# A change to a kernel

A Trainium2 kernel in Tile. Each change is traced through the code before it is run; then its result is given, and at the end why.

## The inputs

From the reference program:

~~~python
D_MODEL = 1024
BATCH = 1
SEQ = 512
DEPTH = 2
D_BRANCH = 512
D_MIX = 3 * D_BRANCH
A_HEADS = 4
A_QK_DIM = 64
A_V_DIM = 2 * A_QK_DIM
A_QK_COLS = A_HEADS * 2 * A_QK_DIM
A_V_COLS = A_HEADS * A_V_DIM
B_HEADS = 4
B_QK_DIM = 64
B_V_DIM = 128
B_QK_COLS = B_HEADS * B_QK_DIM
B_V_COLS = B_HEADS * B_V_DIM
RET_CHUNK = 128
ROPE_BASE = 10000.0
C_GROUPS = 4
C_GROUP_DIM = D_BRANCH // C_GROUPS
POOL_WINDOWS = (2, 4, 8, 16)
NUM_BUCKETS = 32
MAX_DISTANCE = 128
Q_BLOCK = 128
EPS = 1e-6
COLUMN_SIZES = (A_QK_COLS, A_QK_COLS, A_V_COLS, D_BRANCH,
                B_QK_COLS, B_QK_COLS, B_V_COLS, D_BRANCH,
                D_BRANCH, D_BRANCH)
D_IN = 2 * A_QK_COLS + A_V_COLS + 2 * B_QK_COLS + B_V_COLS + 4 * D_BRANCH
kernel_name = "hybrid_diffattn_retention_pool_encoder"
_drawn_inputs = setup_inputs
def setup_inputs(seed: int = 0) -> dict:
    key = jax.random.key(seed)
    ks = jax.random.split(key, 11)
    x = jax.random.normal(ks[0], (BATCH, SEQ, D_MODEL), jnp.float32)
    norm_w = 1.0 + 0.05 * jax.random.normal(ks[1], (DEPTH, D_MODEL), jnp.float32)
    w_in = jax.random.normal(ks[2], (DEPTH, D_MODEL, D_IN), jnp.float32) * D_MODEL ** -0.5
    diff_lambda = 0.1 * jax.random.normal(ks[3], (DEPTH, 4, A_QK_DIM), jnp.float32)
    diff_subln_w = 1.0 + 0.05 * jax.random.normal(ks[4], (DEPTH, A_V_DIM), jnp.float32)
    e = jnp.stack([5.0 + jnp.arange(B_HEADS, dtype=jnp.float32),
                   5.5 + jnp.arange(B_HEADS, dtype=jnp.float32)])
    ret_decay_logit = (jnp.log(jnp.power(2.0, e) - 1.0)[None]
                       + 0.05 * jax.random.normal(ks[5], (DEPTH, 2, B_HEADS), jnp.float32))
    pool_w = jax.random.normal(ks[6], (DEPTH, C_GROUPS, C_GROUP_DIM, C_GROUP_DIM), jnp.float32) * C_GROUP_DIM ** -0.5
    pool_scale = 0.5 + 0.1 * jax.random.normal(ks[7], (DEPTH, D_BRANCH), jnp.float32)
    w_out = jax.random.normal(ks[8], (DEPTH, D_MIX, D_MODEL), jnp.float32) * D_MIX ** -0.5
    rel_bias = 0.1 * jax.random.normal(ks[9], (NUM_BUCKETS, A_HEADS), jnp.float32)
    final_norm_w = 1.0 + 0.05 * jax.random.normal(ks[10], (D_MODEL,), jnp.float32)
    return {'x': x, 'norm_w': norm_w, 'w_in': w_in, 'diff_lambda': diff_lambda,
            'diff_subln_w': diff_subln_w, 'ret_decay_logit': ret_decay_logit,
            'pool_w': pool_w, 'pool_scale': pool_scale, 'w_out': w_out,
            'rel_bias': rel_bias, 'final_norm_w': final_norm_w}
def setup_inputs(seed=0):
    import zlib
    import numpy as np
    out = dict(_drawn_inputs(seed))
    spreads = {}
    factors = {'diff_lambda': 4.214, 'diff_subln_w': 3.336}
    for name, (base, spread) in spreads.items():
        noise = np.random.default_rng([zlib.crc32(name.encode()), seed]).standard_normal(out[name].shape)
        drawn = base * np.exp(spread * noise) if base else spread * noise
        out[name] = __import__('jax').numpy.asarray(drawn.astype(out[name].dtype))
    for name, factor in factors.items():
        out[name] = (out[name] * factor).astype(out[name].dtype)
    return out
~~~

## The kernel

This version passes the check below.

~~~python
import math
from contextlib import ExitStack
import numpy as np
import concourse.bass as bass
import concourse.tile as tile
from concourse import mybir
from concourse._compat import with_exitstack
from concourse.masks import make_identity
F32 = mybir.dt.float32
F32R = mybir.dt.float32r
AF = mybir.ActivationFunctionType
ALU = mybir.AluOpType
AX = mybir.AxisListType
P = 128
S = 512
D = 1024
KD = D // P
NT = S // P
DEPTH = 2
EPS = 1e-6
WINDOWS = (2, 4, 8, 16)
AQ, AK, AV, AG, BQ, BK, BV, BG, CU, CG = 0, 512, 1024, 1536, 2048, 2304, 2560, 3072, 3584, 4096
WBUFS = 5
PADL = 8
UW = PADL + S + 8
ORDER = "bv bqk0 bqk1 bg0 B0 cu0 cg0 bg1 B1 Cy0 cu1 cg1 bg2 B2 Cy1 cu2 cg2 bg3 B3 Cy2 cu3 cg3 qk0 av ag0 qk1 ag1 A0 Cy3 oC0 oC1 Am0 qk2 ag2 A1 Am1 qk3 ag3 A2 Am2 A3 oB0 oB1 oP0 oP1 Am3 oQ0 oQ1".split()
HIGH = {"A": 400, "Am": 400, "B": 0}
@with_exitstack
def trunk(ctx: ExitStack, tc: tile.TileContext, ins: dict, out: bass.AP):
    nc = tc.nc
    x_d = ins["x"][0]
    w_in, w_out = ins["w_in"], ins["w_out"]
    pool = ctx.enter_context(tc.tile_pool(name="sb", bufs=1))
    psum = ctx.enter_context(tc.tile_pool(name="ps", bufs=1, space=bass.MemoryType.PSUM))
    dram = ctx.enter_context(tc.tile_pool(name="dr", bufs=1, space=bass.MemoryType.DRAM))
    def sb(tag, shape, bufs=1, dt=F32, name=None):
        return pool.tile(list(shape), dt, tag=tag, bufs=bufs, name=name or tag)
    def bank(tag, bufs):
        return psum.tile([P, S], F32, tag=tag, bufs=bufs, name=tag)
    def pj():
        return bank("pj", 3)
    def lgp():
        return bank("lg", 2)
    def tpp():
        return bank("tp", 2)
    def ovp():
        return bank("ov", 1)
    def soft():
        return sb("soft", [P, S], 4)
    def ttile(shape=(P, 1024), dt=F32):
        return sb("T", shape, 4, dt)
    def mixed(tag):
        return sb(tag, [P, 2, S], 4, F32R)
    xt = [sb(f"x{t}", [P, D]) for t in range(NT)]
    def load_bcast(row):
        t = sb("wbc", [P, D])
        nc.sync.dma_start(t, row.partition_broadcast(P))
        return t
    nc.sync.dma_start(xt[0], x_d[0:P, :])
    nw = load_bcast(ins["norm_w"][0])
    ident = sb("ident", [P, P])
    make_identity(nc, ident)
    neghalf = sb("neghalf", [P, 4])
    nc.vector.memset(neghalf, -0.5)
    def g_cols(l, c):
        return [w_in[l, :, c:c + P].rearrange("(k p) c -> p k c", p=P)]
    def g_tok(l, c):
        return [w_in[l, g * 256:(g + 1) * 256, c:c + 512].rearrange("(k p) c -> p k c", p=P) for g in range(4)]
    def g_out(l, e0, half):
        return [w_out[l, e0 + g * 256:e0 + (g + 1) * 256, half * 512:(half + 1) * 512]
                .rearrange("(k p) c -> p k c", p=P) for g in range(2)]
    def unit_granules(l, u):
        if u in ("bv", "av"):
            return g_tok(l, BV if u == "bv" else AV)
        kind, i = u[:-1], int(u[-1])
        if kind in ("bg", "ag", "cu", "cg"):
            return g_cols(l, {"bg": BG, "ag": AG, "cu": CU, "cg": CG}[kind] + i * P)
        if kind == "bqk":
            return g_cols(l, BQ + i * P) + g_cols(l, BK + i * P)
        if kind == "qk":
            return g_cols(l, AQ + i * P) + g_cols(l, AK + i * P)
        if kind in ("oA", "oB", "oC"):
            return g_out(l, {"oA": 0, "oB": 512, "oC": 1024}[kind], i)
        if kind in ("oP", "oQ"):
            return g_out(l, 0, i)[0 if kind == "oP" else 1:][:1]
        return []
    granules = [g for l in range(DEPTH) for u in ORDER for g in unit_granules(l, u)]
    wt = []
    wstate = [0]
    def emit_granule():
        src = granules[len(wt)]
        shp = [P, src.shape[1], src.shape[2]]
        raw = sb("wraw", shp, 2)
        nc.sync.dma_start(raw, src)
        hi = sb("wh", shp, WBUFS, F32R)
        nc.scalar.copy(hi, raw)
        lo = sb("wl", shp, WBUFS, F32R)
        nc.vector.tensor_tensor(lo, raw, hi.bitcast(F32), op=ALU.subtract)
        wt.append((hi, lo))
    def take(n):
        i = wstate[0]
        wstate[0] += n
        while len(wt) < min(i + WBUFS, len(granules)):
            emit_granule()
        return wt[i:i + n]
    DUP = nc.gpsimd
    def split(dh, dl, src):
        nc.scalar.copy(dh, src)
        nc.vector.tensor_tensor(dl, src, dh.bitcast(F32), op=ALU.subtract)
    def rms_rows(t, wb, dst):
        st = sb("st", [P, 2], 4)
        nc.scalar.activation(dst, xt[t], AF.Square, accum_out=st[:, 0:1])
        nc.vector.tensor_scalar(st[:, 0:1], st[:, 0:1], 1.0 / D, EPS, op0=ALU.mult, op1=ALU.add)
        nc.gpsimd.tensor_tensor(st[:, 1:2], st[:, 0:1], neghalf[:, 0:1], op=ALU.pow)
        nc.vector.scalar_tensor_tensor(dst, xt[t], st[:, 1:2], wb, op0=ALU.mult, op1=ALU.mult)
    def transpose4(src, step=None):
        tp = tpp()
        for j in range(4):
            blk = src[:, j::4] if step else src[:, j * P:(j + 1) * P]
            nc.tensor.transpose(tp[:, j * P:(j + 1) * P], blk, ident)
        return tp.rearrange("p (j c) -> p j c", j=4)
    def norm_tile(t, wb, hh, hl):
        xs = ttile()
        rms_rows(t, wb, xs)
        for b in range(2):
            tv = transpose4(xs[:, b * 512:(b + 1) * 512])
            split(hh[:, b * 4:b * 4 + 4, t * P:(t + 1) * P], hl[:, b * 4:b * 4 + 4, t * P:(t + 1) * P], tv)
    def mm3(ps, lh, ll, rh, rl, first, last):
        nc.tensor.matmul(ps, lh, rh, start=first, stop=False)
        nc.tensor.matmul(ps, lh, rl, start=False, stop=False)
        nc.tensor.matmul(ps, ll, rh, start=False, stop=last)
    def mm_stacked(ps, qk, m, cols):
        nc.tensor.matmul(ps, qk[:, m, cols], qk[:, 2 + 2 * m, :], start=True, stop=False)
        nc.tensor.matmul(ps, qk[:, m, cols], qk[:, 3 + 2 * m, :], start=False, stop=True)
    def proj_tok(ps, gs, hh, hl, t):
        for k in range(KD):
            wh, wl = gs[k // 2]
            mm3(ps, hh[:, k, t * P:(t + 1) * P], hl[:, k, t * P:(t + 1) * P],
                wh[:, k % 2, :], wl[:, k % 2, :], k == 0, k == KD - 1)
    def proj_T(hh, hl):
        (wh, wl), = take(1)
        ps = pj()
        for k in range(KD):
            mm3(ps, wh[:, k, :], wl[:, k, :], hh[:, k, :], hl[:, k, :], k == 0, k == KD - 1)
        return ps
    def gate(hh, hl):
        ps = proj_T(hh, hl)
        g = sb("gate", [P, S], 2)
        nc.scalar.activation(g, ps, AF.Tanh, scale=0.5)
        nc.vector.scalar_tensor_tensor(g, g, 1.0, ps, op0=ALU.add, op1=ALU.mult)
        return g
    def stack_halves(dst, slots, src, scale, dup):
        for m in range(2):
            a, b = slice(64 * m, 64 * m + 64), slice(64 - 64 * m, P - 64 * m)
            s0 = slots + (2 * m if dup else m)
            hi = dst[a, s0, :]
            lo = dst[a, s0 + 1, :] if dup else dst[b, s0, :]
            if scale is None:
                split(hi, lo, src[a, :])
            else:
                nc.scalar.activation(hi, src[a, :], AF.Copy, scale=scale)
                nc.vector.scalar_tensor_tensor(lo, src[a, :], scale, hi.bitcast(F32), op0=ALU.mult, op1=ALU.subtract)
            if dup:
                DUP.tensor_copy(dst[b, s0:s0 + 2, :], dst[a, s0:s0 + 2, :].bitcast(F32))
    def headnorm(ov, scale, g):
        o = sb("hn", [P, S], 1)
        nc.scalar.copy(o, ov)
        og = sb("og", [P, S], 1)
        nc.vector.scalar_tensor_tensor(og, ov, scale, g, op0=ALU.mult, op1=ALU.mult)
        tv = transpose4(o, step=4)
        st = sb("st4", [P, 8], 2)
        for j in range(4):
            nc.scalar.activation(o[:, j * P:(j + 1) * P], tv[:, j, :], AF.Square, accum_out=st[:, j:j + 1])
        nc.vector.tensor_scalar(st[:, 0:4], st[:, 0:4], 1.0 / P, EPS, op0=ALU.mult, op1=ALU.add)
        nc.gpsimd.tensor_tensor(st[:, 4:8], st[:, 0:4], neghalf, op=ALU.pow)
        row = dram.tile([S], F32, tag="row", bufs=4, name="row")
        nc.sync.dma_start(row.rearrange("(p j) -> p j", j=4), st[:, 4:8])
        rb = o
        nc.sync.dma_start(rb, row.partition_broadcast(P))
        nc.vector.tensor_tensor(og, og, rb, op=ALU.mult)
        return og
    def out_half(ms, half, after=None):
        ne = len(ms)
        gs = take(ne // 2)
        for t in range(NT):
            ps = pj()
            for e in range(ne):
                wh, wl = gs[e // 2]
                mm3(ps, ms[e][:, 0, t * P:(t + 1) * P], ms[e][:, 1, t * P:(t + 1) * P],
                    wh[:, e % 2, :], wl[:, e % 2, :], e == 0, e == ne - 1)
            xs = xt[t][:, half * 512:(half + 1) * 512]
            nc.vector.tensor_tensor(xs, xs, ps, op=ALU.add)
            if after is not None:
                after(t)
    lam_t = [sb(f"lam{l}", [P, 1]) for l in range(DEPTH)]
    cols = sb("cols", [P, 10])
    gdram = dram.tile([4, 1024], F32, tag="gd", name="gd")
    ddram = dram.tile([8, 1024], F32, tag="dd", name="dd")
    edge = sb("edge", [P, 26])
    cosT = sb("cos", [P, S])
    sinT = sb("sin", [P, S])
    def small_tables():
        for q in range(4):
            nc.sync.dma_start(cosT[32 * q:32 * q + 32, :], ins["c_cos"])
            nc.sync.dma_start(sinT[32 * q:32 * q + 32, :], ins["c_sin"][q % 2])
        dec = sb("dec", [8, 16])
        z = dec[:, 0:2]
        for l in range(DEPTH):
            for d in range(2):
                nc.sync.dma_start(dec[4 * l:4 * l + 4, d:d + 1], ins["ret_decay_logit"][l, d].unsqueeze(1))
        az = dec[:, 2:4]
        nc.vector.tensor_scalar(az, z, -1.0, None, op0=ALU.mult)
        nc.vector.tensor_tensor(az, az, z, op=ALU.max)
        y = dec[:, 4:6]
        nc.scalar.activation(y, az, AF.Exp, scale=-1.0)
        s = dec[:, 6:8]
        nc.vector.tensor_scalar(s, y, 2.0, None, op0=ALU.add)
        nc.vector.reciprocal(s, s)
        nc.vector.tensor_tensor(s, s, y, op=ALU.mult)
        s2 = dec[:, 8:10]
        nc.vector.tensor_tensor(s2, s, s, op=ALU.mult)
        acc = dec[:, 10:12]
        nc.vector.memset(acc, 1.0 / 21.0)
        for k in range(9, -1, -1):
            nc.vector.tensor_tensor(acc, acc, s2, op=ALU.mult)
            nc.vector.tensor_scalar(acc, acc, 1.0 / (2 * k + 1), None, op0=ALU.add)
        nc.vector.tensor_tensor(acc, acc, s, op=ALU.mult)
        lg = dec[:, 12:14]
        nc.vector.tensor_scalar(lg, z, 0.0, None, op0=ALU.min)
        nc.vector.scalar_tensor_tensor(lg, acc, -2.0, lg, op0=ALU.mult, op1=ALU.add)
        nb = dec[:, 14:15]
        nc.vector.tensor_scalar(nb, lg[:, 1:2], -1.0, None, op0=ALU.mult)
        dist = ttile()
        nc.sync.dma_start(dist[0:8, :], ins["c_dist"].partition_broadcast(8))
        arg = ttile()
        nc.vector.tensor_scalar(arg[0:8, :], dist[0:8, :], lg[:, 0:1], None, op0=ALU.mult)
        nc.vector.scalar_tensor_tensor(arg[0:8, :], dist[0:8, :], nb, arg[0:8, :], op0=ALU.mult, op1=ALU.min)
        nc.scalar.activation(arg[0:8, :], arg[0:8, :], AF.Exp)
        nc.sync.dma_start(ddram, arg[0:8, :])
        rows = soft()
        nc.sync.dma_start(rows[0:2, 0:P], ins["diff_subln_w"])
        nc.sync.dma_start(rows[2:10, 0:P], ins["pool_scale"].rearrange("l (g c) -> (l g) c", c=P))
        tp = tpp()
        nc.tensor.transpose(tp[:, 0:10], rows[0:10, 0:P], ident[0:10, 0:10])
        for l in range(DEPTH):
            lam_init = 0.8 - 0.6 * math.exp(-0.3 * l)
            nc.vector.tensor_scalar(cols[:, l:l + 1], tp[:, l:l + 1], 0.5 * (1.0 - lam_init), None, op0=ALU.mult)
        nc.vector.tensor_scalar(cols[:, 2:10], tp[:, 2:10], 0.5, None, op0=ALU.mult)
        nc.sync.dma_start(edge, ins["c_edge"].partition_broadcast(P))
        oh = ttile()
        nc.sync.dma_start(oh[0:32, :], ins["c_onehot"])
        rb = sb("rb", [32, 4])
        nc.sync.dma_start(rb, ins["rel_bias"])
        gsb = ttile()
        for i in range(2):
            ps = lgp()
            nc.tensor.matmul(ps[0:4, :], rb, oh[0:32, i * 512:(i + 1) * 512], start=True, stop=True)
            nc.vector.tensor_copy(gsb[0:4, i * 512:(i + 1) * 512], ps[0:4, :])
        nc.sync.dma_start(gdram, gsb[0:4, :])
        dl = soft()
        nc.sync.dma_start(dl, ins["diff_lambda"].rearrange("l a d -> (l a d)").partition_broadcast(P))
        dv = dl.rearrange("p (l a b d) -> p l a b d", l=2, a=2, b=2)
        pr = soft()[:, 0:256].rearrange("p (l a d) -> p l a d", l=2, a=2)
        nc.vector.tensor_tensor(pr, dv[:, :, :, 0, :], dv[:, :, :, 1, :], op=ALU.mult)
        ls = sb("ls", [P, 4])
        nc.vector.tensor_reduce(ls, pr.rearrange("p l a d -> p (l a) d"), axis=AX.X, op=ALU.add)
        nc.scalar.activation(ls, ls, AF.Exp)
        for l in range(DEPTH):
            lam_init = 0.8 - 0.6 * math.exp(-0.3 * l)
            nc.vector.tensor_tensor(lam_t[l], ls[:, 2 * l:2 * l + 1], ls[:, 2 * l + 1:2 * l + 2], op=ALU.subtract)
            nc.vector.tensor_scalar(lam_t[l], lam_t[l], lam_init, None, op0=ALU.add)
    def toeplitz(src, row):
        t = sb("wide", [P, 896], 1)
        nc.sync.dma_start(t, bass.AP(src.tensor, src[row:row + 1, :].offset, [[1, P], [1, 896]]))
        return t
    def toep_tile(t, i):
        return t[:, i * P:i * P + S][:, ::-1]
    class Layer:
        def __init__(self, l):
            self.l = l
            self.hh, self.hl = sb("hh", [P, KD, S], 1, F32R), sb("hl", [P, KD, S], 1, F32R)
            self.gates, self.qk, self.og = {}, {}, {}
            self.mix = {"A": {}, "B": {}, "C": {}}
        def norm(self, t, wb):
            norm_tile(t, wb, self.hh, self.hl)
        def values(self):
            self.vh, self.vl = sb("vh", [P, NT, 512], 1, F32R), sb("vl", [P, NT, 512], 1, F32R)
            gs = take(4)
            for t in range(NT):
                ps = pj()
                proj_tok(ps, gs, self.hh, self.hl, t)
                split(self.vh[:, t, :], self.vl[:, t, :], ps)
        def to_mixed(self, branch, h, og):
            m = mixed("mB" if branch == "B" else "mAC")
            split(m[:, 0, :], m[:, 1, :], og)
            self.mix[branch][h] = m
        def gate(self, key):
            self.gates[key] = gate(self.hh, self.hl)
        def rotated(self):
            ps = proj_T(self.hh, self.hl)
            sw = soft()
            for q in range(4):
                a, b = 32 * q, 32 * (q ^ 1)
                nc.scalar.copy(sw[a:a + 32, :], ps[b:b + 32, :])
            r = soft()
            nc.vector.tensor_tensor(r, ps, cosT, op=ALU.mult)
            nc.vector.tensor_tensor(sw, sw, sinT, op=ALU.mult)
            nc.vector.tensor_tensor(r, r, sw, op=ALU.add)
            return r
        def b_qk(self, pr):
            t = sb("qk", [P, 6, S], 2, F32R)
            stack_halves(t, 0, self.rotated(), None, False)
            stack_halves(t, 2, self.rotated(), None, True)
            self.qk["B", pr] = t
        def b_head(self, h):
            dt_ = toeplitz(ddram, 4 * self.l + h)
            qk = self.qk["B", h // 2]
            ov = ovp()
            for m in range(NT):
                lg = lgp()
                ms = slice(m * P, (m + 1) * P)
                s0 = 2 + 2 * (h % 2)
                nc.tensor.matmul(lg, qk[:, s0, ms], qk[:, h % 2, :], start=True, stop=False)
                nc.tensor.matmul(lg, qk[:, s0 + 1, ms], qk[:, h % 2, :], start=False, stop=True)
                s = soft()
                nc.vector.scalar_tensor_tensor(s, lg, 0.125, toep_tile(dt_, m), op0=ALU.mult, op1=ALU.mult)
                it = ttile([P, 2, S], F32R)
                split(it[:, 0, :], it[:, 1, :], s)
                mm3(ov, self.vh[:, m, h * P:(h + 1) * P], self.vl[:, m, h * P:(h + 1) * P],
                    it[:, 0, :], it[:, 1, :], m == 0, m == NT - 1)
            self.to_mixed("B", h, headnorm(ov, 0.5, self.gates["bg", h]))
        def a_qk(self, h):
            t = sb("qk", [P, 6, S], 2, F32R)
            stack_halves(t, 0, proj_T(self.hh, self.hl), 0.125, False)
            stack_halves(t, 2, proj_T(self.hh, self.hl), None, True)
            self.qk["A", h] = t
        def a_head(self, h):
            qk = self.qk["A", h]
            bt = toeplitz(gdram, h)
            ov = ovp()
            for half in range(2):
                ah, al = ttile([P, NT, 256], F32R), ttile([P, NT, 256], F32R)
                for i2 in range(2):
                    i = half * 2 + i2
                    st = sb("sm", [P, 8], 4)
                    e = []
                    for mp in range(2):
                        lg = lgp()
                        mm_stacked(lg, qk, mp, slice(i * P, (i + 1) * P))
                        s = soft()
                        nc.vector.tensor_tensor_reduce(s, lg, toep_tile(bt, i), scale=1.0, scalar=-3e38,
                                                       op0=ALU.add, op1=ALU.max, accum_out=st[:, mp:mp + 1])
                        nc.vector.tensor_scalar(st[:, 2 + mp:3 + mp], st[:, mp:mp + 1], -1.0, None, op0=ALU.mult)
                        nc.scalar.activation(s, s, AF.Exp, bias=st[:, 2 + mp:3 + mp], accum_out=st[:, 4 + mp:5 + mp])
                        e.append(s)
                    nc.vector.reciprocal(st[:, 6:8], st[:, 4:6])
                    nc.vector.tensor_tensor(st[:, 7:8], st[:, 7:8], lam_t[self.l], op=ALU.mult)
                    nc.scalar.activation(e[1], e[1], AF.Copy, scale=st[:, 7:8])
                    nc.vector.scalar_tensor_tensor(e[0], e[0], st[:, 6:7], e[1], op0=ALU.mult, op1=ALU.subtract)
                    tv = transpose4(e[0])
                    split(ah[:, :, i2 * P:(i2 + 1) * P], al[:, :, i2 * P:(i2 + 1) * P], tv)
                for kt in range(NT):
                    mm3(ov[:, half * 256:(half + 1) * 256], self.vh[:, kt, h * P:(h + 1) * P],
                        self.vl[:, kt, h * P:(h + 1) * P], ah[:, kt, :], al[:, kt, :], kt == 0, kt == NT - 1)
            self.og[h] = headnorm(ov, cols[:, self.l:self.l + 1], self.gates["ag", h])
        def c_pool(self, gi):
            if gi == 0:
                pw = sb("wraw", [P, 8, P], 2)[:, 0:4, :]
                nc.sync.dma_start(pw, ins["pool_w"][self.l].rearrange("g c d -> c g d"))
                self.pwh, self.pwl = sb("pwh", [P, 4, P], 1, F32R), sb("pwl", [P, 4, P], 1, F32R)
                split(self.pwh, self.pwl, pw)
            w = WINDOWS[gi]
            hw = w // 2
            ps = proj_T(self.hh, self.hl)
            u = sb("u", [P, UW], 1)
            nc.gpsimd.memset(u[:, 0:PADL], 0.0)
            nc.gpsimd.memset(u[:, PADL + S:UW], 0.0)
            nc.scalar.copy(u[:, PADL:PADL + S], ps)
            c = sb("uc", [P, UW], 1)
            n, step, cur = UW, 1, u
            while step < w:
                n -= step
                nc.vector.tensor_tensor(c[:, 0:n], cur[:, 0:n], cur[:, step:step + n], op=ALU.add)
                cur = c
                step *= 2
            ws = c[:, PADL - hw:PADL - hw + S]
            nc.vector.tensor_tensor(ws[:, 0:hw], ws[:, 0:hw], edge[:, 2 * hw - 2 - gi:3 * hw - 2 - gi], op=ALU.mult)
            if hw > 1:
                nc.vector.tensor_tensor(ws[:, S - hw + 1:S], ws[:, S - hw + 1:S], edge[:, 3 * hw - 2 - gi:4 * hw - 3 - gi], op=ALU.mult)
            nc.vector.scalar_tensor_tensor(ws, ws, 1.0 / w, u[:, PADL:PADL + S], op0=ALU.mult, op1=ALU.subtract)
            m = mixed("mAC")
            split(m[:, 0, :], m[:, 1, :], ws)
            self.mix["C"][gi] = m
        def c_mix(self, gi):
            m = self.mix["C"][gi]
            y = pj()
            mm3(y, self.pwh[:, gi, :], self.pwl[:, gi, :], m[:, 0, :], m[:, 1, :], True, True)
            cc = 2 + 4 * self.l + gi
            g = self.gates["cg", gi]
            nc.vector.scalar_tensor_tensor(g, y, cols[:, cc:cc + 1], g, op0=ALU.mult, op1=ALU.mult)
            split(m[:, 0, :], m[:, 1, :], g)
        def run(self, u, after):
            if u in ("bv", "av"):
                self.values()
                return
            kind, i = u[:-1], int(u[-1])
            if kind in ("bg", "ag", "cg"):
                self.gate((kind, i))
            elif kind == "bqk":
                self.b_qk(i)
            elif kind == "B":
                self.b_head(i)
            elif kind == "qk":
                self.a_qk(i)
            elif kind == "A":
                self.a_head(i)
            elif kind == "Am":
                self.to_mixed("A", i, self.og[i])
            elif kind == "cu":
                self.c_pool(i)
            elif kind == "Cy":
                self.c_mix(i)
            else:
                br, es = {"oP": ("A", (0, 1)), "oQ": ("A", (2, 3))}.get(kind, (kind[1], range(4)))
                out_half([self.mix[br][e] for e in es], i, after)
    lay = Layer(0)
    for t in range(NT):
        if t > 0:
            nc.sync.dma_start(xt[t], x_d[t * P:(t + 1) * P, :])
        lay.norm(t, nw)
        emit_granule()
    for l in range(DEPTH):
        nxt = None
        for n, u in enumerate(ORDER):
            if l == 0 and n == 1:
                small_tables()
            if u == ORDER[-1]:
                if l + 1 < DEPTH:
                    nw = load_bcast(ins["norm_w"][l + 1])
                    nxt = Layer(l + 1)
                    def after(t):
                        nxt.norm(t, nw)
                else:
                    fw = load_bcast(ins["final_norm_w"])
                    def after(t):
                        y = ttile()
                        rms_rows(t, fw, y)
                        nc.sync.dma_start(out[0, t * P:(t + 1) * P, :], y)
            if u[:-1] in HIGH:
                with tc.high_priority(HIGH[u[:-1]]):
                    lay.run(u, None)
            else:
                lay.run(u, after if u == ORDER[-1] else None)
        lay = nxt
def _constants():
    lin = np.linspace(0.0, 1.0, 32, dtype=np.float32)
    theta = np.float32(1.0) / (10000.0 ** lin.astype(np.float64)).astype(np.float32)
    ang = (theta[:, None] * np.arange(S, dtype=np.float32)[None, :]).astype(np.float64)
    cos = np.cos(ang).astype(np.float32)
    sin = np.sin(ang).astype(np.float32)
    rel = 511 - np.arange(1024)
    dist = rel.astype(np.float32)
    onehot = np.zeros((32, 1024), np.float32)
    for j, r in enumerate(rel):
        n = abs(int(r))
        b = n
        if n >= 8:
            b = 8
            while b < 15 and n * n >= 64 * 2 ** (b - 7):
                b += 1
        onehot[b + (16 if r > 0 else 0), j] = 1.0
    edge = np.ones(26, np.float32)
    for gi, w in enumerate(WINDOWS):
        hw = w // 2
        o = 2 * hw - 2 - gi
        for p in range(hw):
            edge[o + p] = w / (p + hw)
        for i, p in enumerate(range(S - hw + 1, S)):
            edge[o + hw + i] = w / (S - (p - hw))
    return {
        "c_cos": cos,
        "c_sin": np.stack([-sin, sin]),
        "c_dist": dist,
        "c_onehot": onehot,
        "c_edge": edge,
    }
_INS = ["x", "norm_w", "w_in", "diff_lambda", "diff_subln_w", "ret_decay_logit", "pool_w", "pool_scale", "w_out",
        "rel_bias", "final_norm_w"]
def kernel(**inputs):
    import concourse.bacc as bacc
    from concourse.bass_utils import run_bass_kernel_spmd
    nc = bacc.Bacc("TRN2", target_bir_lowering=False, num_devices=1, dynamic_dma_scratch_size=1024)
    arrays, aps = {}, {}
    values = {n: np.ascontiguousarray(inputs[n]) for n in _INS}
    values.update(_constants())
    for name, a in values.items():
        arrays[f"in_{name}"] = a
        aps[name] = nc.dram_tensor(f"in_{name}", a.shape, mybir.dt.from_np(a.dtype), kind="ExternalInput").ap()
    o = nc.dram_tensor("out_0", (1, S, D), F32, kind="ExternalOutput").ap()
    with tile.TileContext(nc, schedule_with_timeline_sim=True) as tc:
        trunk(tc, aps, o)
    r = run_bass_kernel_spmd(nc, [arrays], core_ids=[0])
    return r.results[0]["out_0"]
~~~

## The check

Each version is built for the chip and then run in the instruction-level simulator with its race detector on. The run must end, and the outputs must be finite and agree with the reference within bounds. A version can fail by a data race, a semaphore race, a deadlock, NaN or inf, wrong values, a read of memory that it has not written, or a refusal by the build. The simulator fills memory that was never written with NaN and refuses most reads of bytes that still belong to an earlier tile. Tile gives a tile its slot at its first write; tiles of one tag take their slots in the order in which the code first writes them, while other ready work may be reordered; a deadlock over slots is found when the kernel is built.

## Change 1, to the kernel above

~~~diff
--- before.py
+++ after.py
@@ -5,7 +5,6 @@
 import concourse.tile as tile
 from concourse import mybir
 from concourse._compat import with_exitstack
-from concourse.masks import make_identity
 F32 = mybir.dt.float32
 F32R = mybir.dt.float32r
 AF = mybir.ActivationFunctionType
@@ -24,19 +23,256 @@
 PADL = 8
 UW = PADL + S + 8
 ORDER = "bv bqk0 bqk1 bg0 B0 cu0 cg0 bg1 B1 Cy0 cu1 cg1 bg2 B2 Cy1 cu2 cg2 bg3 B3 Cy2 cu3 cg3 qk0 av ag0 qk1 ag1 A0 Cy3 oC0 oC1 Am0 qk2 ag2 A1 Am1 qk3 ag3 A2 Am2 A3 oB0 oB1 oP0 oP1 Am3 oQ0 oQ1".split()
-HIGH = {"A": 400, "Am": 400, "B": 0}
+HIGH = {"A": 2000, "Am": 2000, "B": 300}
+def _axes(text):
+    out, group = [], None
+    for w in text.replace("(", " ( ").replace(")", " ) ").split():
+        if w == "(":
+            group = []
+        elif w == ")":
+            out.append(group)
+            group = None
+        elif group is not None:
+            group.append(w)
+        else:
+            out.append([w])
+    return out
+class View:
+    def __init__(self, base, p0, p1, idx, steps):
+        self.base, self.p0, self.p1, self.idx, self.steps = base, p0, p1, idx, steps
+    def __getitem__(self, key):
+        key = key if isinstance(key, tuple) else (key,)
+        a, b, _ = key[0].indices(self.p1 - self.p0)
+        return View(self.base, self.p0 + a, self.p0 + b, self.idx[key[1:]], self.steps + (("get", key),))
+    def bitcast(self, dt):
+        return View(self.base, self.p0, self.p1, self.idx, self.steps + (("bitcast", dt),))
+    def rearrange(self, pattern, **sizes):
+        if self.base.space == "dram":
+            return View(self.base, self.p0, self.p1, self.idx, self.steps + (("rearrange", pattern, sizes),))
+        lhs, rhs = (_axes(t) for t in pattern.split("->"))
+        dims = {}
+        for group, n in zip(lhs[1:], self.idx.shape):
+            known = 1
+            for g in group:
+                known *= sizes.get(g, 1)
+            for g in group:
+                dims[g] = sizes.get(g, n // known)
+        flat = [g for group in lhs[1:] for g in group]
+        want = [g for group in rhs[1:] for g in group]
+        idx = self.idx.reshape([dims[g] for g in flat]).transpose([flat.index(g) for g in want])
+        idx = idx.reshape([math.prod(dims[g] for g in group) for group in rhs[1:]])
+        return View(self.base, self.p0, self.p1, idx, self.steps + (("rearrange", pattern, sizes),))
+    def partition_broadcast(self, n):
+        return View(self.base, self.p0, self.p1, self.idx, self.steps + (("pbroadcast", n),))
+    def toeplitz(self, row):
+        return View(self.base, self.p0, self.p1, self.idx, self.steps + (("toeplitz", row),))
+    def mask(self):
+        if self.base.space == "dram":
+            return 1
+        m = np.zeros(self.base.free, np.uint8)
+        m[self.idx.reshape(-1)] = 1
+        return int.from_bytes(np.packbits(m).tobytes(), "big")
+    def resolve(self):
+        t = self.base.real
+        for step in self.steps:
+            if step[0] == "get":
+                t = t[step[1]]
+            elif step[0] == "bitcast":
+                t = t.bitcast(step[1])
+            elif step[0] == "rearrange":
+                t = t.rearrange(step[1], **step[2])
+            elif step[0] == "pbroadcast":
+                t = t.partition_broadcast(step[1])
+            else:
+                t = bass.AP(t.tensor, t[step[1]:step[1] + 1, :].offset, [[1, P], [1, 896]])
+        return t
+class Base:
+    def __init__(self, space, tag, shape, bufs, dt):
+        self.space, self.tag, self.shape, self.bufs, self.dt = space, tag, list(shape), bufs, dt
+        self.free = math.prod(shape[1:])
+        self.writes, self.reads, self.left, self.slot, self.real, self.last, self.first, self.chain = [], [], 0, None, None, 0, None, None
+class Op:
+    __slots__ = ("engine", "method", "args", "kw", "deps", "users", "bases", "prio", "need", "ready", "end", "time",
+                 "kind", "hold", "unit", "nb", "start")
+LATENCY = {("PE", "PE"): 0, ("DVE", "DVE"): 60, ("ACT", "ACT"): 60, ("POOL", "POOL"): 60, ("SP", "SP"): 0}
+class Recorder:
+    def __init__(self):
+        self.ops, self.boost, self.unit = [], 0, ""
+        for name, engine in (("tensor", "PE"), ("vector", "DVE"), ("scalar", "ACT"), ("gpsimd", "POOL"), ("sync", "SP")):
+            setattr(self, name, _Engine(self, name, engine))
+    def tile(self, space, tag, shape, bufs, dt):
+        b = Base(space, tag, shape, bufs, dt)
+        return View(b, 0, shape[0], np.arange(b.free).reshape(shape[1:]), ())
+    def add(self, name, engine, method, args, kw):
+        op = Op()
+        op.engine, op.method, op.args, op.kw = engine, (name, method), args, kw
+        op.prio, op.unit = len(self.ops) - self.boost, self.unit
+        outs = [args[0]] + ([kw["accum_out"]] if "accum_out" in kw else [])
+        ins = [v for v in list(args[1:]) + [x for k, x in kw.items() if k != "accum_out"] if isinstance(v, View)]
+        deps, bases = {}, []
+        for views, write in ((ins, False), (outs, True)):
+            for v in views:
+                if not isinstance(v, View):
+                    continue
+                b, m = v.base, v.mask()
+                if b not in bases:
+                    bases.append(b)
+                def hits(entries):
+                    return [e for e in entries if e[1] < v.p1 and v.p0 < e[2] and e[3] & m]
+                for e in hits(b.writes) + (hits(b.reads) if write else []):
+                    if e[0] is not op:
+                        deps[id(e[0])] = e[0]
+                entry = (op, v.p0, v.p1, m)
+                if write:
+                    def covered(e):
+                        return v.p0 <= e[1] and e[2] <= v.p1 and not e[3] & ~m and e[0] is not op
+                    b.writes = [e for e in b.writes if not covered(e)] + [entry]
+                    b.reads = [e for e in b.reads if not covered(e)]
+                else:
+                    b.reads.append(entry)
+        if engine == "PE":
+            b = outs[0].base
+            if b.chain is not None:
+                deps[id(b.chain)] = b.chain
+            b.chain = op
+        for b in bases:
+            b.left += 1
+            if b.first is None:
+                b.first = op
+            else:
+                deps[id(b.first)] = b.first
+        op.bases, op.deps, op.users = bases, list(deps.values()), []
+        op.time, op.hold = cost(engine, method, args, kw)
+        self.ops.append(op)
+    def schedule(self):
+        for op in self.ops:
+            op.need, op.ready, op.end = len(op.deps), 0, None
+            for d in op.deps:
+                d.users.append(op)
+        fifo, slots = {}, {}
+        first = set()
+        for op in self.ops:
+            op.nb = 0
+            for b in op.bases:
+                if id(b) not in first:
+                    first.add(id(b))
+                    fifo.setdefault(b.tag, []).append((b, op))
+                    slots.setdefault(b.tag, [(0, i) for i in range(b.bufs)])
+                    op.nb += 1
+        heads = {t: 0 for t in fifo}
+        free = {e: 0 for e in ("PE", "DVE", "ACT", "POOL", "SP")}
+        pools = {e: [] for e in free}
+        bus, order = 0, []
+        def enable(op):
+            if op.need == 0 and op.nb == 0:
+                pools[op.engine].append(op)
+        def grant(tag):
+            q = fifo[tag]
+            while heads[tag] < len(q) and slots[tag]:
+                b, op = q[heads[tag]]
+                slots[tag].sort()
+                t, i = slots[tag].pop(0)
+                b.slot = i
+                heads[tag] += 1
+                op.ready = max(op.ready, t)
+                op.nb -= 1
+                enable(op)
+        for op in self.ops:
+            if op.need == 0 and op.nb == 0:
+                pools[op.engine].append(op)
+        for tag in fifo:
+            grant(tag)
+        while len(order) < len(self.ops):
+            best = None
+            for e, pl in pools.items():
+                if pl:
+                    t = max(free[e], min(op.ready for op in pl))
+                    if best is None or t < best[0]:
+                        best = (t, e)
+            assert best is not None, "the order of the units leaves every engine waiting"
+            t, e = best
+            pl = pools[e]
+            op = min((o for o in pl if o.ready <= t + SLACK[e]), key=lambda o: o.prio)
+            pl.remove(op)
+            start = max(t, op.ready)
+            op.start = start
+            free[e] = start + op.hold
+            if e == "SP":
+                bus = max(bus, start + 1500) + op.time
+                op.end = bus + 900
+            else:
+                op.end = start + op.time
+            order.append(op)
+            for b in op.bases:
+                b.left -= 1
+                b.last = max(b.last, op.end + 60)
+                if b.left == 0:
+                    slots[b.tag].append((b.last, b.slot))
+                    grant(b.tag)
+            for u in op.users:
+                u.need -= 1
+                u.ready = max(u.ready, op.end + LATENCY.get((op.engine, u.engine), 250 if "PE" in (op.engine, u.engine) else 130))
+                enable(u)
+        self.span = max(op.end for op in order)
+        return order
+class _Engine:
+    def __init__(self, rec, name, engine):
+        self._rec, self._name, self._engine = rec, name, engine
+    def __getattr__(self, method):
+        return lambda *args, **kw: self._rec.add(self._name, self._engine, method, args, kw)
+SLACK = {"PE": 40, "DVE": 40, "ACT": 40, "POOL": 0, "SP": 0}
+def cost(engine, method, args, kw):
+    out = args[0]
+    n = out.idx.size if isinstance(out, View) else 0
+    psum = any(isinstance(a, View) and a.base.space == "psum" for a in args)
+    if engine == "PE":
+        if method == "transpose":
+            return 109, 109
+        f32 = args[1].base.dt == F32 and not any(s[0] == "bitcast" for s in args[1].steps)
+        if f32:
+            return 2 * 110 + 4 * n * 0.417, 2 * 110 + 4 * n * 0.417
+        t = max(107, n * 0.417) + 2.5
+        return t, t
+    if engine == "SP":
+        nbytes = (out.p1 - out.p0) * n * 4 if isinstance(out, View) and out.base.space != "dram" else P * D * 4
+        if isinstance(out, View) and out.base.space == "dram":
+            nbytes = 16384
+        return nbytes / 360.0, 460
+    if engine == "DVE":
+        if method == "tensor_tensor":
+            t = 1.041 * n + 69
+        elif method == "scalar_tensor_tensor":
+            t = 1.041 * n + 127
+        elif method == "tensor_scalar":
+            t = (1.17 if psum else 0.64) * n + 69
+        elif method == "tensor_copy":
+            t = (1.04 if psum else 0.521) * n + 68
+        elif method == "reciprocal":
+            t = 6.2 * n + 69
+        else:
+            t = 1.041 * max(n, 2) + 75
+        return t, t
+    if engine == "ACT":
+        t = 0.833 * n + (52 if psum else 94)
+        for k in ("bias", "scale"):
+            t += 93 * isinstance(kw.get(k), View)
+        t += 93 * ("accum_out" in kw)
+        return t, t
+    if method == "tensor_tensor":
+        return 300 + 164 * n, 300 + 164 * n
+    return 60 + 1.3 * n, 60 + 1.3 * n
 @with_exitstack
 def trunk(ctx: ExitStack, tc: tile.TileContext, ins: dict, out: bass.AP):
-    nc = tc.nc
+    nc = Recorder()
     x_d = ins["x"][0]
     w_in, w_out = ins["w_in"], ins["w_out"]
     pool = ctx.enter_context(tc.tile_pool(name="sb", bufs=1))
     psum = ctx.enter_context(tc.tile_pool(name="ps", bufs=1, space=bass.MemoryType.PSUM))
     dram = ctx.enter_context(tc.tile_pool(name="dr", bufs=1, space=bass.MemoryType.DRAM))
     def sb(tag, shape, bufs=1, dt=F32, name=None):
-        return pool.tile(list(shape), dt, tag=tag, bufs=bufs, name=name or tag)
+        return nc.tile("sb", tag, shape, bufs, dt)
     def bank(tag, bufs):
-        return psum.tile([P, S], F32, tag=tag, bufs=bufs, name=tag)
+        return nc.tile("psum", tag, [P, S], bufs, F32)
     def pj():
         return bank("pj", 3)
     def lgp():
@@ -59,7 +295,7 @@
     nc.sync.dma_start(xt[0], x_d[0:P, :])
     nw = load_bcast(ins["norm_w"][0])
     ident = sb("ident", [P, P])
-    make_identity(nc, ident)
+    nc.sync.dma_start(ident, ins["c_ident"])
     neghalf = sb("neghalf", [P, 4])
     nc.vector.memset(neghalf, -0.5)
     def g_cols(l, c):
@@ -103,7 +339,7 @@
         while len(wt) < min(i + WBUFS, len(granules)):
             emit_granule()
         return wt[i:i + n]
-    DUP = nc.gpsimd
+    DUP = nc.vector
     def split(dh, dl, src):
         nc.scalar.copy(dh, src)
         nc.vector.tensor_tensor(dl, src, dh.bitcast(F32), op=ALU.subtract)
@@ -173,7 +409,7 @@
             nc.scalar.activation(o[:, j * P:(j + 1) * P], tv[:, j, :], AF.Square, accum_out=st[:, j:j + 1])
         nc.vector.tensor_scalar(st[:, 0:4], st[:, 0:4], 1.0 / P, EPS, op0=ALU.mult, op1=ALU.add)
         nc.gpsimd.tensor_tensor(st[:, 4:8], st[:, 0:4], neghalf, op=ALU.pow)
-        row = dram.tile([S], F32, tag="row", bufs=4, name="row")
+        row = nc.tile("dram", "row", [S], 4, F32)
         nc.sync.dma_start(row.rearrange("(p j) -> p j", j=4), st[:, 4:8])
         rb = o
         nc.sync.dma_start(rb, row.partition_broadcast(P))
@@ -194,8 +430,8 @@
                 after(t)
     lam_t = [sb(f"lam{l}", [P, 1]) for l in range(DEPTH)]
     cols = sb("cols", [P, 10])
-    gdram = dram.tile([4, 1024], F32, tag="gd", name="gd")
-    ddram = dram.tile([8, 1024], F32, tag="dd", name="dd")
+    gdram = nc.tile("dram", "gd", [4, 1024], 1, F32)
+    ddram = nc.tile("dram", "dd", [8, 1024], 1, F32)
     edge = sb("edge", [P, 26])
     cosT = sb("cos", [P, S])
     sinT = sb("sin", [P, S])
@@ -271,7 +507,7 @@
             nc.vector.tensor_scalar(lam_t[l], lam_t[l], lam_init, None, op0=ALU.add)
     def toeplitz(src, row):
         t = sb("wide", [P, 896], 1)
-        nc.sync.dma_start(t, bass.AP(src.tensor, src[row:row + 1, :].offset, [[1, P], [1, 896]]))
+        nc.sync.dma_start(t, src.toeplitz(row))
         return t
     def toep_tile(t, i):
         return t[:, i * P:i * P + S][:, ::-1]
@@ -446,12 +682,21 @@
                         y = ttile()
                         rms_rows(t, fw, y)
                         nc.sync.dma_start(out[0, t * P:(t + 1) * P, :], y)
-            if u[:-1] in HIGH:
-                with tc.high_priority(HIGH[u[:-1]]):
-                    lay.run(u, None)
-            else:
-                lay.run(u, after if u == ORDER[-1] else None)
+            nc.boost, nc.unit = HIGH.get(u[:-1], 0), u
+            lay.run(u, after if u == ORDER[-1] else None)
+            nc.boost = 0
         lay = nxt
+    pools = {"sb": pool, "psum": psum, "dram": dram}
+    with tc.manual_schedule():
+        for op in nc.schedule():
+            for b in op.bases:
+                if b.real is None:
+                    name = f"{b.tag}_{b.slot}"
+                    b.real = pools[b.space].tile(b.shape, b.dt, tag=name, bufs=1, name=name)
+            def real(v):
+                return v.resolve() if isinstance(v, View) else v
+            name, method = op.method
+            getattr(getattr(tc.nc, name), method)(*[real(a) for a in op.args], **{k: real(v) for k, v in op.kw.items()})
 def _constants():
     lin = np.linspace(0.0, 1.0, 32, dtype=np.float32)
     theta = np.float32(1.0) / (10000.0 ** lin.astype(np.float64)).astype(np.float32)
@@ -478,6 +723,7 @@
         for i, p in enumerate(range(S - hw + 1, S)):
             edge[o + hw + i] = w / (S - (p - hw))
     return {
+        "c_ident": np.eye(P, dtype=np.float32),
         "c_cos": cos,
         "c_sin": np.stack([-sin, sin]),
         "c_dist": dist,
@@ -497,7 +743,7 @@
         arrays[f"in_{name}"] = a
         aps[name] = nc.dram_tensor(f"in_{name}", a.shape, mybir.dt.from_np(a.dtype), kind="ExternalInput").ap()
     o = nc.dram_tensor("out_0", (1, S, D), F32, kind="ExternalOutput").ap()
-    with tile.TileContext(nc, schedule_with_timeline_sim=True) as tc:
+    with tile.TileContext(nc) as tc:
         trunk(tc, aps, o)
     r = run_bass_kernel_spmd(nc, [arrays], core_ids=[0])
     return r.results[0]["out_0"]
~~~

### Trace

1. The hunks, in order.
- The `make_identity` import is removed, and `HIGH` becomes 2000, 2000, 300.
- New classes `View`, `Base`, `Op`, `Recorder`, `_Engine` and a function `cost` record each instruction, derive dependencies, grant slots per tag and sort the instructions.
- `nc = Recorder()`. `sb`, `bank`, `row`, `gdram` and `ddram` become recorded tiles.
- `ident` [128,128] is loaded by DMA from a new input `c_ident`.
- `DUP` moves from GpSimd to VectorE and touches `qk` slots 2 to 5.
- `toeplitz` becomes a deferred step.
- `tc.high_priority` gives way to `nc.boost`. Replay runs under `tc.manual_schedule()` with tags `f"{b.tag}_{b.slot}"` and `bufs=1`.
- `schedule_with_timeline_sim` is removed.

2. Does every call survive recording? All engine calls pass the output as `args[0]`. Inputs and `out[0, ...]` are plain APs, skipped by `isinstance(v, View)`.
- `hh[:, b*4:b*4+4, cols]` indexes `idx` of shape (8,512) with `key[1:]`.
- `toep_tile` gives `idx[i*P:i*P+S][::-1]`.
- `dv` reshapes 512 to (2,2,2,64), with `d = 512 // 8 = 64`.
- `"p l a d -> p (l a) d"` takes l=2, a=2, d=64 and yields (4,64).
- `row` has shape [512], so `np.arange(1).reshape(shape[1:])` is a 0-d array with `free` 1. The DRAM branch of `rearrange` returns before touching it.
- In `cost`, every PE `args[1]` is a View.

Recording completes.

3. Does replay get legal operands? `xt[0]`, `ident`, `gdram` and `ddram` resolve with no steps to the pool tile itself, which is the object the old code passed. The `toeplitz` step rebuilds `bass.AP(t.tensor, t[row:row+1, :].offset, [[1, P], [1, 896]])`. It reads elements 0 to 127+895 = 1022 of a 1024-element row. `ident` is written whole by its DMA, and every transpose depends on that write through `hits(b.writes)`. `tc.manual_schedule` is not defined in the printed lines, so its behaviour is not argued here.

4. Are the recorded dependencies complete? Reads depend on overlapping writes. Writes depend on overlapping writes and reads.
- Pruning removes only entries that the new write covers and already depends on, so the order carries over transitively.
- In-place instructions read and write the same base. In `nc.vector.tensor_tensor(xs, xs, ps)` the read entry is added first, and `e[0] is not op` prevents a self-edge.
- `accum_out` counts as an output. `bias=` and `scale=` Views count as inputs.
- Matmuls into one PSUM tile are ordered by `b.chain`, so `start=True` precedes its followers.
- In `a_head`, half 0's twelve matmuls into `ov[:, 0:256]` all precede half 1's `start=True`. The Trainium skill, PSUM — Partial Sum Buffer, states that a first matmul clears the bank's bits but not its data. Half 0's finished sums therefore stay.

5. DRAM masks are 1 over the view's range `p0:p1`. For `row`, the write `dma_start(row.rearrange(...), st[:, 4:8])` and the read `dma_start(rb, row.partition_broadcast(P))` both span 0:512. The read follows the write. `ddram` is written at 0:8 and read by `toeplitz` at 0:8, and `gdram` likewise at 0:4. In `headnorm`, the DMA into `rb = o` covers all of `o`. It depends on the four Square writes and on the transposes that read `o[:, j::4]`. The emitted order keeps every true dependency, and Tile derives its semaphores from the real tiles in that order.

6. Can slot granting stall the recorder's `assert best is not None`? Bases of a tag are granted in first-use order, and a slot returns when `b.left == 0`. That matches the old rule of first writes in code order with the same `bufs`. The tight tags, run by hand:
- `wh`, 5 slots. `bv` calls `take(4)` at i=0, which emits up to granule 4 and uses 0 to 3. The next take at i=4 emits 5 to 8, which need the slots of 0 to 3, already consumed in program order. A take at i emits up to i+4, so it needs only granules up to i-1 freed.
- `mAC`, 4 slots. C0 to C3 are freed by `oC1`, which comes before `Am0`.
- `gate`, 2 slots. `cg0` and `bg1` are live together, `B1` frees `bg1` and `Cy0` frees `cg0`. Later `cg3` and `ag0` hold both slots when `ag1` asks. `A0` and `Cy3` come later in program order but need no new gate slot. `ag1` holds one `pj` bank while it waits, and `Cy3` takes the next of three. `qk1` needs a second `qk` slot, and B pair 0 and pair 1 are finished by then.
- `hh`, 1 slot. Layer 1's `hh` waits for `ag3`, which comes before `oQ1`.
- `og`, 1 slot. `Am0` frees it before `A1`.

Every request is met by work that does not need the awaited slot.

7. Can Tile deadlock on the fixed order? A base's first instruction enters a pool only after `grant`, and that happens after the previous holder's last instruction is in `order`. `deps[id(b.first)]` holds the base's other instructions behind that first one. Each real tag `T_0`, `wh_3` and so on therefore sees tiles with disjoint lifetimes in emitted order, and every wait points backward. The first toucher is a write each time: `cols` by `tensor_scalar`, `u` by `memset`, `dec` by a DMA, `pwh` by `scalar.copy`. No tile is read before it has a slot.

8. Space. Each tag gets `bufs` real tags, each no larger than the old maximum. PSUM is pj 3 + lg 2 + tp 2 + ov 1 = 8 banks, and live tiles stay in separate banks. `ident` keeps 512 bytes per partition.

9. The move to `DUP = nc.vector`. The copy is `tensor_copy(dst[b, s0:s0+2, :], dst[a, s0:s0+2, :].bitcast(F32))`.
- For m=0 it copies partitions 0:64 to 64:128 at s0=2.
- For m=1 it copies 64:128 to 0:64 at s0=4.
- Source and destination are disjoint partitions, so the overlap trouble of the two-port mode does not arise.
- It has one SBUF input, so it is not the two-input, split-quadrant case that the Trainium skill, VectorE: DVE Perf Modes, describes as a hang.
- In `stack_halves` the other VectorE instructions are the `lo` writes. In the B case these have `src[a]` and `hi` on the same partitions, and in the A case `src` is in PSUM.
- VectorE already writes F32R `qk` with a 64-partition shift when `lo = dst[b, s0, :]`. Both starts, 0 and 64, are quadrant boundaries.
- The copy's read overlaps the `hi` and `lo` writes in mask and partitions, so it depends on both. The values are copied unchanged.

10. Weighing. No fault follows from the printed lines: dependencies are complete, slot reuse is ordered and the arithmetic is unchanged. The riskiest new access is the reuse of a real slot such as `T_k` by a reordered tile. The lines `if b.left == 0: slots[b.tag].append(...)` and `deps[id(b.first)] = b.first` close it. The remaining doubt is a build refusal of `tc.manual_schedule` or of the shifted VectorE copy, which the printed lines do not decide. The forecast is that this version passes.

Verdict before the run: it passes the check (chance of passing: 77 in 100).

### Result

The version passed the check.

## Why change 1 passed

A near version deadlocked:

~~~text
DeadlockException: Deadlock detected!
Tile u_0_74 (needed by I-75, InstMemset from kernel.py::690) is waiting for a slot of tag 'u_0' (without tag= or offset=, a tile's tag is its name) of pool 'sb' (bufs=1); all of that tag's slots are held by u_0_67.
Tile T_0_144 (needed by I-145, InstDMACopy from kernel.py::690) is waiting for a slot of tag 'T_0' (without tag= or offset=, a tile's tag is its name) of pool 'sb' (bufs=1); all of that tag's slots are held by T_0_104.
If the tiles on a line above must be live at the same time, raise bufs= for their tag or give some of them another tag.
  line 737, in kernel: with tile.TileContext(nc) as tc:
~~~

From that version to this one:

~~~diff
--- before.py
+++ after.py
@@ -91,5 +91,5 @@
         self.space, self.tag, self.shape, self.bufs, self.dt = space, tag, list(shape), bufs, dt
         self.free = math.prod(shape[1:])
-        self.writes, self.reads, self.left, self.slot, self.real, self.last = [], [], 0, None, None, 0
+        self.writes, self.reads, self.left, self.slot, self.real, self.last, self.first, self.chain = [], [], 0, None, None, 0, None, None
 class Op:
     __slots__ = ("engine", "method", "args", "kw", "deps", "users", "bases", "prio", "need", "ready", "end", "time",
@@ -131,6 +131,15 @@
                 else:
                     b.reads.append(entry)
+        if engine == "PE":
+            b = outs[0].base
+            if b.chain is not None:
+                deps[id(b.chain)] = b.chain
+            b.chain = op
         for b in bases:
             b.left += 1
+            if b.first is None:
+                b.first = op
+            else:
+                deps[id(b.first)] = b.first
         op.bases, op.deps, op.users = bases, list(deps.values()), []
         op.time, op.hold = cost(engine, method, args, kw)
~~~

The fragile place is the replay: each recorded tile becomes a real tile with tag `f"{b.tag}_{b.slot}"` and `bufs=1`, so a new tile must not be written in the emitted order before the previous holder's last access. `grant` holds back only the first recorded toucher of a base, through `op.nb`. Other writers to disjoint bytes of that base get no edge from `hits`.

The line `deps[id(b.first)] = b.first` puts all of them behind that first toucher, and so behind `if b.left == 0`. This rule comes from the code; the build-time slot deadlock is the check's rule.

The near version lacked that line. In `c_pool`, `memset(u[:, 0:PADL], 0.0)` is the gated toucher, while `memset(u[:, PADL + S:UW], 0.0)` has no inputs and overlaps no earlier write. It was free from time 0 for all eight `u` tiles (4 groups, 2 layers). The message shows a memset asking for `u_0` while `u_0_67` holds it. Only `c_pool` makes `u` tiles, so both are among these eight. `grant` keeps the gated memset behind the whole previous tile, so the overlap needs an ungated memset emitted early. The `T_0` line names only a DMA; which one is not shown, and it may be waiting behind the same disorder.

`b.chain` keeps transposes into disjoint columns of one PSUM tile in code order; a version with `b.first` alone is not run.

The trace in hindsight. The forecast was right. Step 7 decided it: it named `deps[id(b.first)]` as what holds a base's other instructions behind the granted one, giving disjoint lifetimes per real tag, which is the line the near version lacked. Steps 6 and 10 supported it.

Step 3 left `tc.manual_schedule` open as unprinted, and step 9 partly leaned on an existing shifted VectorE write. The result settles both doubts for the build and the simulator: neither was refused. It settles nothing about the shifted copy on the chip.

To carry over. Where a kernel reorders its own instructions and maps tiles to one-slot tags, check that every writer of a tile, including input-free ones on disjoint bytes such as a second memset, is held until the previous tile of that tag has had its last access.
